# A change to a kernel

A Trainium2 kernel in raw Bass. Each change is traced through the code before it is run; then its result is given, and at the end why.

## The inputs

From the reference program:

~~~python
D_MODEL = 2048
BATCH = 1
SEQ = 256
DEPTH = 1
DEC_BATCH = 8
DEC_SEQ = 4
PAST_LEN = 1024
PAGE_SIZE = 128
MLSTM_HEADS = 8
MLSTM_DH = 128
MLSTM_W = MLSTM_HEADS * MLSTM_DH
MLSTM_CHUNK = 64
MOBA_HEADS = 8
MOBA_DH = 128
MOBA_W = MOBA_HEADS * MOBA_DH
MOBA_BLOCK = 256
MOBA_TOPK = 3
MOBA_QCHUNK = 32
N_MEM = 256
XATTN_HEADS = 4
XATTN_DH = 128
XATTN_W = XATTN_HEADS * XATTN_DH
D_FF = -(-8 * D_MODEL // (3 * 256)) * 256
NORM_EPS = 1e-6
IN_SPLITS = (MLSTM_W, MLSTM_W, MLSTM_W, MLSTM_W, 2 * MLSTM_HEADS, MOBA_W, MOBA_W, MOBA_W, D_MODEL, D_MODEL)
IN_WIDTH = sum(IN_SPLITS)
IN_OFFSETS = tuple(sum(IN_SPLITS[:i + 1]) for i in range(len(IN_SPLITS) - 1))
kernel_name = 'hybrid_mlstm_moba_xattn_decode_step'
~~~

The reference program's inputs, by name, type and shape:

~~~text
x_prompt: float32 [1, 256, 2048]
x_sample: float32 [8, 4, 2048]
cache_k: float32 [1, 80, 128, 8, 128]
cache_v: float32 [1, 80, 128, 8, 128]
cache_mem_k: float32 [1, 8, 256, 4, 128]
cache_mem_v: float32 [1, 8, 256, 4, 128]
state_C: float32 [1, 8, 8, 128, 128]
state_n: float32 [1, 8, 8, 128]
state_m: float32 [1, 8, 8]
page_table: int32 [8, 8]
mem_prompt: float32 [1, 256, 2048]
norm_mix: float32 [1, 2048]
w_in: float32 [1, 2048, 11280]
b_if: float32 [1, 16]
mh_gain: float32 [1, 1024]
w_proj_m: float32 [1, 1024, 2048]
w_proj_a: float32 [1, 1024, 2048]
w_out: float32 [1, 2048, 2048]
norm_xattn: float32 [1, 2048]
norm_mem: float32 [1, 2048]
w_xq: float32 [1, 2048, 512]
w_xk: float32 [1, 2048, 512]
w_xv: float32 [1, 2048, 512]
w_xo: float32 [1, 512, 2048]
norm_ffn: float32 [1, 2048]
w_ffn_gate: float32 [1, 2048, 5632]
w_ffn_up: float32 [1, 2048, 5632]
w_ffn_down: float32 [1, 5632, 2048]
norm_final: float32 [2048]
~~~

## The kernel

This version passes the check below. Parts that the changes do not touch are left out, as marked.

~~~python
import numpy as np
import concourse.bass as bass
from concourse import mybir
from contextlib import ExitStack
F32 = mybir.dt.float32
F32R = mybir.dt.float32r
I32 = mybir.dt.int32
ACT = mybir.ActivationFunctionType
ALU = mybir.AluOpType
AX = mybir.AxisListType.X
ds = bass.ds
P = 128
D = 2048
KT = D // P
TP, NB, TS = 256, 8, 4
NS = NB * TS
NT = TP + NS
H, DH = 8, 128
XH = 4
# ... lines 20 to 22 left out
MEM = 256
FH = FF // P // 2
FU = FH // 2
OWN = NS - TS
NEG = -1e30
EPS = 1e-6
SCALE = float(DH) ** -0.5
# ... lines 30 to 38 left out
def constants():
    at = np.arange(P)
# ... lines 41 to 70 left out
class Phase:
# ... lines 72 to 84 left out
    def slot(self, u):
        return self.slots[u]
# ... lines 87 to 94 left out
    def conv(self, i, c):
        return i * self.convs + (self.conv0 + c)
    def half(self, c):
        return (self.conv0 + c) % 2
    def bank(self, t):
        return (self.tile0 + t) % 2
    def evacs(self, i, t):
        return i * (self.tiles // 2) + (self.tile0 + t) // 2
def wait(eng, sem, value):
    if not (isinstance(value, int) and value <= 0):
        eng.wait_ge(sem, value)
# ... lines 106 to 111 left out
        self.eng, self.sem, self.base, self.k, self.i, self.per = eng, sem, 0, 0, 0, 0
# ... lines 113 to 120 left out
    def run(self, ins):
        ins.then_inc(self.sem, 1)
        self.k += 1
    def sync(self):
        self.eng.wait_ge(self.sem, self.i * self.per + (self.base + self.k))
def build(nc, a, o):
# ... lines 127 to 144 left out
    p_up, p_dn = [], []
# ... lines 146 to 149 left out
    with ctx:
        arena_at = (nc.sbuf_base + 31) // 32 * 32
        top = [arena_at]
        def at(name, shape, offset, dt=F32):
            return nc.alloc_sbuf_tensor_at(name, shape, dt, offset=offset)
        def put(name, shape, dt=F32):
            off = top[0]
            n = 4 * int(np.prod(shape[1:]))
            top[0] = off + (n + 31) // 32 * 32
            assert top[0] <= nc.sbuf_usable_end, (name, top[0])
            return at(name, shape, off, dt)
        def sem(name):
            return ctx.enter_context(nc.semaphore(name))
        raw = [put(f"raw{s}", [P, UNIT]) for s in range(SLOTS)]
# ... lines 164 to 170 stand in the diff
        gains = put("gains", [P, 88])
        bif = put("b_if", [16, 1])
        K = {}
        off = 0
        for name, w in CONST.items():
            K[name] = blob[:, off:off + w]
# ... lines 177 to 186 left out
        top[0] = free0
        first_scratch = norm_scratch(0, ("sq", "tmp", "ms", "r", "u"))
        top[0] = ha0
        htmp = put("m_htmp", [P, 2, NT])
        gT = at("m_gT", [16, NT], ha0)
        arow = at("m_arow", [H, 2, NT], ha0)
        gtok = put("m_gtok", [P, 3, 16])
        lf, btok, atok, m0tok, mt = [put(f"m_{n}", [P, 3, H]) for n in ("lf", "b", "a", "m0", "mt")]
        aT = put("m_aT", [H, NT])
# ... lines 196 to 213 left out
        top[0] = s0
# ... lines 215 to 224 left out
        top[0] = s0 + 4 * (2 * H * NS + H * P)
# ... lines 226 to 234 left out
        top[0] = s0
# ... lines 236 to 238 left out
        top[0] = s0
        memT = put("c_memT", [P, KT, MEM])
        behind = top[0]
        later_scratch = norm_scratch(1, ("sq", "tmp"))
        top[0] = free0
# ... lines 244 to 246 left out
        top[0] = s0
# ... lines 248 to 250 left out
        top[0] = free0
        xrow = at("c_rows", [P, 2, XH * DH], free0)
        xP, xPT = put("c_P", [P, XH, 2, MEM]), put("c_PT", [P, XH, 2 * MEM])
        octx = put("c_ctx", [P, XH, NT])
        ctxh, ctxl = put("c_ctx_hi", [P, XH, NT], F32R), put("c_ctx_lo", [P, XH, NT], F32R)
        xmx, xsm = put("c_max", [P, XH, 2]), put("c_sum", [P, XH, 2])
        smx, ssm = put("c_smax", [P, 2]), put("c_ssum", [P, 2])
        xKT = [put(f"c_KT{n}", [P, 4, P]) for n in range(2)]
        assert top[0] <= s0
        top[0] = behind
        xq = put("c_qT", [P, XH, NT])
        xDP, xPTs = put("c_Ps", [P, 2, MEM]), put("c_PTs", [P, 4, P])
        xqpad = put("c_qpad", [P, NB, XH * (NS + TS)])
        top[0] = free0
# ... lines 265 to 271 stand in the diff
        ML_DVE, MO_DVE = 38, 7
        sqb = X[:].rearrange("p h c -> p (h c)")[:, 0:768].rearrange("p (r h c) -> p r h c", r=3, h=2)
        def sems(prefix, names):
            return [sem(prefix + n) for n in names.split()]
        const_in, ones_set, params_in, outs = sems("", "const_in ones_set params_in small_outputs_stored")
        landed = [sem(f"raw_landed{s}") for s in range(SLOTS)]
        slot_read = [sem(f"slot_read{s}") for s in range(SLOTS)]
        hi_ready, gemm_done = sems("", "hi_ready gemm_done")
        evac_done = [sem(f"evac_done{b}") for b in range(2)]
        tp_done, tp_even, tp_odd, gains_t, gains_set = sems("", "tp_done tp_even_copied tp_odd_copied gains_transposed gains_set")
# ... lines 282 to 289 stand in the diff
            "w_ready qc_copied k_transposed k_copied glast_psum glast_exponents wend_ready sw_ready sw_transposed swt_copied "
            "tq_ready kw_ready vexp_ready numerators numerators_copied squares meansq rstd h_scaled "
            "h_transposed tmp_ready h_hi h_lo c_added cp_ready c_decayed c_in c_stored cp_stored v_transposed v_copied "
            "n_ready n_transposed n_out_ready")
        (a_s1, a_x, a_p, a_pn, a_ptr, a_ptc, a_pv, a_tmp, a_hi, a_lo, a_ktr, a_kc, a_vtr, a_vc, a_ks, a_vs, a_vcp) = sems(
            "a_", "scores x_ready p_ready p_scaled p_transposed pt_copied pv tmp_ready h_hi h_lo k_transposed k_copied "
            "v_transposed v_copied k_stored v_stored v_sample_copied")
        (d_tab, d_pg, d_q, d_tr, d_ss, d_kta, d_ktd, d_sc, d_sm, d_p, d_pn, d_ptr, d_ptc, d_pva, d_pvb, d_va, d_vb, d_ht, d_h,
         d_hi, d_lo) = sems("d_", "table_in pages_in q_ready k_transposed scores_done k_copied_even k_copied_odd scores_of_batch "
# ... lines 299 to 311 stand in the diff
            return raw[s][:].rearrange("p (k c) -> p k c", c=256)[:, :, j * P:(j + 1) * P]
        def like(half, src):
            k, c = src.shape[1:]
            return half[:].rearrange("p k c -> p (k c)")[:, 0:k * c].rearrange("p (k c) -> p k c", c=c)
        def tok3(bank):
            return bank[:, 0:384].rearrange("p (r c) -> p r c", c=P)
# ... lines 318 to 321 left out
        def _(sp):
            sp.dma_start(blob[:], a["blob"]).then_inc(const_in, 16)
            def load(ph, i, u, dst, src):
                s = ph.slot(u)
                hold(sp, slot_read[s], ph.reads(i, u))
                sp.dma_start(dst, src).then_inc(landed[s], 16)
# ... lines 328 to 403 left out
            for f in range(2):
                with sp.Fori(0, FH // 2) as i:
                    load(p_up[f], i, 0, full(p_up[f], 0), w_g[:, :, ds(i * 256 + f * FH * P, 256)])
                    load(p_up[f], i, 1, full(p_up[f], 1), w_u[:, :, ds(i * 256 + f * FH * P, 256)])
                with sp.Fori(0, 8) as i:
# ... lines 409 to 414 stand in the diff
            nc.gpsimd.memset(m0tok[:], 0.0).then_inc(m_zero, 1)
            for buf in (gtok, gm, wend, hs):
# ... lines 417 to 421 left out
            def load_c(i):
                for hh in range(2):
                    gp.dma_start(C0[:, hh, :, :], cs[:, ds(2 * i + hh, 1), :, :].rearrange("k h b v -> k (h b) v")).then_inc(m_c0in, 16)
# ... lines 425 to 441 left out
            gp.wait_ge(m_no, 2)
            gp.dma_start(o["m_prompt"].rearrange("l b h -> (l b) h"), mt[P - 1:P, 1, :]).then_inc(outs, 16)
            gp.dma_start(o["m_sample"].rearrange("l b h -> (l b) h"), mt[TS - 1:NS:TS, 2, :]).then_inc(outs, 16)
            gp.dma_start(o["n_sample"].rearrange("l b h d -> (l b h) d"), noutS[:]).then_inc(outs, 16)
            gp.dma_start(o["n_prompt"].rearrange("l b h d -> (l b h) d"), noutP[:]).then_inc(outs, 16)
            def store_kv(i, ready, stored, st, op, os_):
                hold(gp, ready, i + 1)
                for t in range(2):
                    gp.dma_start(op[0, 0, t * P:(t + 1) * P, ds(2 * i, 2), :], st[:, t, :, :]).then_inc(stored, 16)
                gp.dma_start(os_.rearrange("l b t h d -> (l b t) h d")[:, ds(2 * i, 2), :], st[0:NS, 2, :, :]).then_inc(stored, 16)
            with gp.Fori(0, 4) as i:
                store_kv(i, a_vc, a_vs, vst, o["v_prompt"], o["v_sample"])
                nc.gpsimd.tensor_copy(Vs[:, ds(2 * i, 2), :], vst[0:NS, 2, :, :]).then_inc(a_vcp, 1)
                store_kv(i, a_kc, a_ks, kst, o["k_prompt"], o["k_sample"])
            gp.wait_ge(c_kvc, 4)
# ... lines 457 to 470 stand in the diff
            gp.wait_ge(a_vs, 16 * 12)
            gp.wait_ge(outs, 64)
        @block.scalar
        def _(act):
            ac = Chain(act, ach)
            def hi(ph, i, u, c, src):
                act.wait_ge(landed[ph.slot(u)], ph.landed(i, u))
                wait(act, gemm_done, ph.conv(i, c - 1))
                nc.scalar.activation(like(wh[ph.half(c)], src), src, ACT.Copy).then_inc(hi_ready, 1)
            def norm(q, src, n):
                sq, _, nms, nr, nu = later_scratch if q else first_scratch
                for k in range(0, KT, 2):
                    wait(act, sq_used, KT * q + k - 3)
                    nc.scalar.activation(sq[:, k % 4, 0:n], src[:, k, :], ACT.Square).then_inc(sq_ready, 1)
                act.wait_ge(ms_ready, q + 1)
                nc.scalar.activation(nu[:, 0:n], nms[:, 0:n], ACT.Ln).then_inc(ln_ready, 1)
                act.wait_ge(ln_ready, q + 1)
                nc.scalar.activation(nr[:, 0:n], nu[:, 0:n], ACT.Exp, scale=-0.5).then_inc(r_ready, 1)
            def norm_hi(q, n, g_, dst):
                ntmp = (later_scratch if q else first_scratch)[1]
                act.wait_ge(nt_ready, 4 * q + g_ + 1)
                nc.scalar.activation(dst[:, 4 * g_:4 * g_ + 4, 0:n], ntmp[:, g_ % 2, :, 0:n], ACT.Copy).then_inc(nh_ready, 1)
            for n in (0, 2, 4, 6, 8):
                act.wait_ge(tp_done, n + 1)
                if n < 8:
                    t, k4 = n // 4, n % 4
                    nc.scalar.activation(xT[:, 4 * k4:4 * k4 + 4, t * P:(t + 1) * P],
                                         B[2 + n % 4][:].rearrange("p (k c) -> p k c", c=P), ACT.Copy).then_inc(tp_even, 1)
                else:
                    nc.scalar.activation(xT[:, :, TP:NT], B[2][:].rearrange("p (k c) -> p k c", c=NS), ACT.Copy).then_inc(tp_even, 1)
            act.wait_ge(tp_even, 5)
            act.wait_ge(tp_odd, 4)
            hi(p_gate, 0, 0, 0, gate_src)
            norm(0, xT, NT)
            for g_ in range(4):
                norm_hi(0, NT, g_, xh)
# ... lines 507 to 518 stand in the diff
                src = G[p_ml.bank(t)][:, 0:NT]
                if u == 3:
                    ins = nc.scalar.activation(mo[:, hh, :], src, ACT.Exp, scale=-1.0)
                else:
                    ins = nc.scalar.activation((mv, mq, mk)[u][:, hh, :], src, ACT.Copy, scale=SCALE if u == 2 else 1.0)
                ins.then_inc(evac_done[p_ml.bank(t)], 1)
            def ml_attn(p, j):
                if j == 0:
                    act.wait_ge(m_g, p + 1)
                    nc.scalar.activation(wprev[:], wprev[:], ACT.Exp).then_inc(m_em, 1)
                    nc.scalar.activation(emm[:], emm[:], ACT.Exp).then_inc(m_em, 1)
                    for hh in range(2):
                        nc.scalar.activation(X[:, hh, 0:P], X[:, hh, 0:P], ACT.Exp, bias=ng[:, 0, hh:hh + 1])
                        nc.scalar.activation(X[:, hh, P:384], X[:, hh, P:384], ACT.Exp, bias=ng[:, 1, hh:hh + 1])
                        nc.scalar.activation(X[0:32, hh, 384:416], X[0:32, hh, 384:416], ACT.Exp,
                                             bias=ng[0:32, 2, hh:hh + 1]).then_inc(m_w, 1)
# ... lines 535 to 584 left out
            def mo_evac(i, t):
# ... lines 586 to 588 left out
                scale = SCALE if u == 1 else 1.0
# ... lines 590 to 647 left out
            def a_copy(dst, src):
                return nc.scalar.activation(dst, src, ACT.Copy)
# ... lines 650 to 687 left out
            for n in (0, 2, 4, 6):
                act.wait_ge(tp_done, 9 + n + 1)
                t, k4 = n // 4, n % 4
# ... lines 691 to 712 left out
            for j in range(2, 8):
                mem_hi(j)
                mem_evac(j - 2)
                if j == 4:
                    act.wait_ge(evac_done[0], p_mem.evacs(0, (0 + p_mem.tile0) % 2))
                    act.wait_ge(evac_done[1], p_mem.evacs(0, (1 + p_mem.tile0) % 2))
# ... lines 719 to 726 left out
            for n in range(4):
                act.wait_ge(c_kvt, n + 1)
                a_copy((mVt, mKt)[n // 2][:, n % 2, :], B[2 + n][:]).then_inc(c_kvc, 1)
            for j in range(2, 6):
                if j < 4:
                    xq_hi(j)
# ... lines 733 to 754 stand in the diff
                hi(p_xo, 0, j // 2, j, xo_src(j))
            act.wait_ge(c_xo, 4)
            act.wait_ge(c_out, 64)
            hi(p_up[0], 0, 0, 0, src256(p_up[0].slot(0), 0))
            norm(3, xT, NT)
            for g_ in range(4):
                norm_hi(3, NT, g_, xh)
            def up_evac(f, i, t):
                ph = p_up[f]
                act.wait_ge(gemm_done, ph.conv(i, t + 1))
                a_copy(fg[:, t, :], G[ph.bank(t)][:, 0:NT])
                nc.scalar.activation(fe[:, t, :], G[ph.bank(t)][:, 0:NT], ACT.Exp, scale=-1.0).then_inc(evac_done[ph.bank(t)], 1)
            def up_hi(f, i):
                act.wait_ge(f_a, i * 2 + (2 + f * FH))
                a_copy(fah[:, ds(i * 2, 2), :], fa[:]).then_inc(f_hi, 1)
# ... lines 770 to 777 left out
            for f in range(2):
                up_body(f, 0, True)
                with act.Fori(1, FH // 2) as i:
                    up_body(f, i, False)
                def dn_hi(i, j):
                    hi(p_dn[f], i, j // 2, j, src256(p_dn[f].slot(j // 2), j % 2)[:, 0:FU])
                dn_hi(0, 0)
# ... lines 785 to 800 stand in the diff
            def lo(ph, i, u, c, src):
                dve.wait_ge(hi_ready, ph.conv(i, c + 1))
                nc.vector.tensor_tensor(like(wl[ph.half(c)], src), src, like(wh[ph.half(c)], src).bitcast(F32),
                                        ALU.subtract).then_inc(slot_read[ph.slot(u)], 1)
            def norm(q, src, n, lo_first=None):
                sq, _, nms, nr, nu = later_scratch if q else first_scratch
                for k in range(1, KT, 2):
                    wait(dve, sq_used, KT * q + k - 3)
                    nc.vector.tensor_tensor(sq[:, k % 4, 0:n], src[:, k, :], src[:, k, :], ALU.mult).then_inc(sq_odd, 1)
                if lo_first:
                    lo_first()
                dve.wait_ge(sq_used, KT * (q + 1))
                nc.vector.tensor_scalar(nms[:, 0:n], B[2][:, 0:n], 1.0 / D, EPS, ALU.mult, ALU.add).then_inc(ms_ready, 1)
                dve.wait_ge(r_ready, q + 1)
                dve.wait_ge(ms_ready, q + 1)
                dc.run(nc.vector.tensor_tensor(nu[:, 0:n], nr[:, 0:n], nr[:, 0:n], ALU.mult))
                dc.sync()
                dc.run(nc.vector.tensor_tensor(nu[:, 0:n], nu[:, 0:n], nms[:, 0:n], ALU.mult))
                dc.sync()
                dc.run(nc.vector.tensor_scalar(nu[:, 0:n], nu[:, 0:n], -0.5, 1.5, ALU.mult, ALU.add))
                dc.sync()
                dc.run(nc.vector.tensor_tensor(nr[:, 0:n], nr[:, 0:n], nu[:, 0:n], ALU.mult))
                dc.sync()
            def norm_x(q, src, gain, n, g_):
                _, ntmp, _, nr, _ = later_scratch if q else first_scratch
# ... lines 826 to 846 left out
            for n in (1, 3, 5, 7):
                dve.wait_ge(tp_done, n + 1)
                t, k4 = n // 4, n % 4
                nc.vector.tensor_copy(xT[:, 4 * k4:4 * k4 + 4, t * P:(t + 1) * P],
                                      B[2 + n % 4][:].rearrange("p (k c) -> p k c", c=P)).then_inc(tp_odd, 1)
            dve.wait_ge(gains_t, 1)
            nc.vector.tensor_copy(gains[:], B[6][:, 0:88]).then_inc(gains_set, 1)
            nc.vector.tensor_copy(n0T[:], B[7][:, 0:64]).then_inc(gains_set, 1)
            dve.wait_ge(gains_set, 2)
            dve.wait_ge(tp_even, 5)
# ... lines 857 to 880 stand in the diff
            nnv = nnew[:].rearrange("p (b h) -> p h b", h=H)
            def ml_arow(p):
                for hh in range(2):
                    nc.vector.tensor_scalar(arow[:, hh, :], aT[:], ident[0:H, ds(2 * p + hh, 1)], None, ALU.mult).then_inc(m_arow, 1)
            def vexp_of(hh):
                nc.vector.tensor_tensor(vexp[:], mV[0:32, 2, hh, 0:P].unsqueeze(1).broadcast_to([32, NB, P]),
                                        wsel[:, hh, :].unsqueeze(2).broadcast_to([32, NB, P]), ALU.mult).then_inc(m_vx, 1)
# ... lines 888 to 1149 left out
            def add_to_x(ph, i, t, conv, m):
                dve.wait_ge(gemm_done, ph.conv(i, conv + 1))
                nc.vector.tensor_tensor(xT[:, m, :], xT[:, m, :], G[ph.bank(t)][:, 0:NT].unsqueeze(1), ALU.add).then_inc(evac_done[ph.bank(t)], 1)
# ... lines 1153 to 1161 left out
            for n in (1, 3, 5, 7):
                dve.wait_ge(tp_done, 9 + n + 1)
                t, k4 = n // 4, n % 4
# ... lines 1165 to 1189 left out
            for j in range(2, 8):
                mem_lo(j)
                if j == 4:
                    for b in range(2):
                        dve.wait_ge(evac_done[b], p_mem.evacs(0, (b + p_mem.tile0) % 2))
                    norm(2, xT, NT)
                if j > 4:
                    norm_step(2, xT, 16, NT, j - 5, xh, xl)
            xq_lo(0)
            norm_step(2, xT, 16, NT, 3, xh, xl)
            for j in range(1, 4):
                xq_lo(j)
            for b in range(2):
# ... lines 1203 to 1209 stand in the diff
            nc.vector.tensor_copy(xqpad[:].rearrange("p b (h c) -> p b h c", c=NS + TS)[:, :, :, 0:TS],
# ... lines 1211 to 1232 stand in the diff
            for u in range(2):
                dve.wait_ge(c_spv, u + 1)
                nc.vector.tensor_copy(xrow[:, u, :], B[5 + u][:]).then_inc(c_st, 1)
            for u in range(2):
                dve.wait_ge(c_rows, u + 1)
                for h in range(XH):
                    last = nc.vector.tensor_copy(octx[:, h, TP + 16 * u:TP + 16 * u + 16].rearrange("p (b t) -> p b t", t=TS),
                                                 B[2 + u][:, h * P:(h + 1) * P].rearrange("p (b c) -> p b c", c=NS)[:, :, h * TS:(h + 1) * TS])
            last.then_inc(c_ctx, 1)
            dve.wait_ge(c_ctx, 3)
            dve.wait_ge(c_chi, 1)
            nc.vector.tensor_tensor(ctxl[:], octx[:], ctxh[:].bitcast(F32), ALU.subtract).then_inc(c_clo, 1)
            def xo_add(c):
                dve.wait_ge(gemm_done, p_xo.conv(0, c + 1))
# ... lines 1247 to 1285 left out
            for f in range(2):
# ... lines 1287 to 1293 left out
                lo(ph, 0, 0, 0, src256(ph.slot(0), 0)[:, 0:FU])
                up_mul(f, FH // 2 - 1, 1)
                up_lo(f, FH // 2 - 1)
                def dn_body(i, first):
                    for j in range(4):
                        if j or not first:
                            lo(ph, i, j // 2, j, src256(ph.slot(j // 2), j % 2)[:, 0:FU])
# ... lines 1301 to 1323 stand in the diff
            def tile(ph, i, u, c, t, n=NT, x_sem=None, x0=0, x=None):
                s, half, bank = ph.slot(u), ph.half(c), ph.bank(t)
                rh, rl = x or (xh, xl)
                pe.wait_ge(slot_read[s], ph.reads(i, u, c % 2 + 1))
                wait(pe, evac_done[bank], ph.evacs(i, t))
                for k in range(KT):
# ... lines 1330 to 1335 left out
                last.then_inc(gemm_done, 1)
            def norm(q, n):
                sq = (later_scratch if q else first_scratch)[0]
                for k in range(KT):
                    pe.wait_ge((sq_ready, sq_odd)[k % 2], KT // 2 * q + k // 2 + 1)
                    mm(B[2][:, 0:n], ones[:], sq[:, k % 4, 0:n], start=k == 0, stop=k == KT - 1).then_inc(sq_used, 1)
            def one(out, lhsT, rhs, start=True, stop=True):
                return mm(out, lhsT, rhs, start=start, stop=stop)
            def tr(out, src):
                n = src.shape[0]
                return nc.tensor.transpose(out, src, ident[0:n, 0:n])
            pe.wait_ge(const_in, 16)
            pe.wait_ge(ones_set, 1)
            for n in range(9):
                t, k4 = n // 4, n % 4
# ... lines 1351 to 1360 left out
                last.then_inc(tp_done, 1)
            pe.wait_ge(params_in, PARAMS)
            tr(B[6][:, 0:88], grow[:])
            tr(B[7][:, 0:64], n0raw[:]).then_inc(gains_t, 1)
            pe.drain().then_inc(slot_read[0], 1)
            pe.drain().then_inc(slot_read[1], 1)
            pe.wait_ge(tp_even, 5)
            norm(0, NT)
            tile(p_gate, 0, 0, 0, 0, x_sem=xn_ready)
            pe.wait_ge(evac_done[0], 1)
# ... lines 1371 to 1387 stand in the diff
                    tr(banks[hh][:, 0:P], src[:, hh, 0:P])
                    tr(banks[hh][:, P:2 * P], src[:, hh, P:TP])
                    last = tr(banks[hh][0:32, 2 * P:3 * P], src[:, hh, TP:NT])
                return last
            def ml_attn(p, j):
                if j == 0:
                    pe.wait_ge(evac_done[p_ml.bank(5)], p_ml.evacs(p, 5) + 1)
                    pe.wait_ge(evac_done[p_ml.bank(4)], p_ml.evacs(p, 4) + 1)
# ... lines 1396 to 1611 left out
            for n in range(8):
                t, k4 = n // 4, n % 4
# ... lines 1614 to 1628 left out
            for j in range(8):
                if j == 4:
                    pe.wait_ge(ms_ready, 2)
                    norm(2, NT)
                tile(p_mem, 0, j // 2, j, j, n=MEM, x_sem=None if j else xn_ready, x0=4, x=(mxh, mxl))
            for j in range(4):
                tile(p_xq, 0, j // 2, j, j, x_sem=None if j else xn_ready, x0=8)
                if j == 0:
                    for b in range(2):
                        pe.wait_ge(evac_done[b], p_xq.evacs(0, (b + p_xq.tile0) % 2))
                    for n in range(4):
                        for h in range(XH):
                            last = tr(B[2 + n][:, h * P:(h + 1) * P], (mvT, mkT)[n // 2][:, h, (n % 2) * P:(n % 2 + 1) * P])
                        last.then_inc(c_kvt, 1)
            pe.wait_ge(c_kvc, 4)
            for b in range(2):
                pe.wait_ge(evac_done[b], p_up[0].evacs(0, (b + p_up[0].tile0) % 2))
# ... lines 1646 to 1652 stand in the diff
            def xscore(n, m, kt):
                b, c = n // 2, n // 8 * MEM + (n % 2) * P
                return one(B[6][b % 4 * NS:b % 4 * NS + NS, c:c + P], xqpad[:, b, m * NS:(m + 1) * NS], kt, start=m == 0, stop=m == XH - 1)
# ... lines 1656 to 1681 stand in the diff
                pe.wait_ge(landed[s], p_xv.landed(0, u))
                for b in range(4):
                    for m in range(2):
                        c = (2 * b + m) * XH * DH
                        last = one(B[5 + u][b * NS:(b + 1) * NS, :], xPTs[:, 2 * u + m, b * NS:(b + 1) * NS], raw[s][:, c:c + XH * DH],
                                   start=m == 0, stop=m == 1)
                last.then_inc(slot_read[s], 1)
                pe.drain().then_inc(c_spv, 1)
            for u in range(2):
                pe.wait_ge(c_st, u + 1)
                for h in range(XH):
                    last = tr(B[2 + u][:, h * P:(h + 1) * P], xrow[:, u, h * P:(h + 1) * P])
                last.then_inc(c_rows, 1)
            pe.wait_ge(c_clo, 1)
            for c in range(4):
# ... lines 1697 to 1701 left out
                for m in range(4):
                    out = B[4 * (c % 2) + m][:, 0:NT]
                    for k in range(XH):
                        cols = slice(m * P, (m + 1) * P)
# ... lines 1706 to 1711 left out
            for f in range(2):
# ... lines 1713 to 1720 left out
                def dn_tile(i, j, first):
                    u, t, half = j // 2, j % 2, ph.half(j)
                    if first and j % 2 == 0:
                        pe.wait_ge(f_lo, f * (FH // 2) + (FU // 2 + 1, FH // 2)[u])
                    pe.wait_ge(slot_read[ph.slot(u)], ph.reads(i, u, t + 1))
                    if u == 0:
                        pe.wait_ge(evac_done[ph.bank(t)], ph.evacs(i, t))
                    out = G[ph.bank(t)][:, 0:NT]
                    for k in range(FU):
                        kk = u * FU + k
                        mm(out, wh[half][:, k, :], fah[:, kk, :], start=kk == 0, stop=False)
                        mm(out, wh[half][:, k, :], fal[:, kk, :], start=False, stop=False)
                        last = mm(out, wl[half][:, k, :], fah[:, kk, :], start=False, stop=kk == FH - 1)
# ... lines 1734 to 1753 stand in the diff
    mem_k_prompt=(1, 1, MEM, XH, DH), mem_v_prompt=(1, 1, MEM, XH, DH),
    k_sample=(1, NB, TS, H, DH), v_sample=(1, NB, TS, H, DH), C_sample=(1, NB, H, DH, DH),
    n_sample=(1, NB, H, DH), m_sample=(1, NB, H))
# ... lines 1757 to 1771 left out
~~~

## The check

Each version is built for the chip and then run in the instruction-level simulator with its race detector on. The run must end, and the outputs must be finite and agree with the reference within bounds. A version can fail by a data race, a semaphore race, a deadlock, NaN or inf, wrong values, a read of memory that it has not written, or a refusal by the build. The simulator fills memory that was never written with NaN and refuses most reads of bytes that still belong to an earlier tile.

## Change 1, to the kernel above

~~~diff
--- before.py
+++ after.py
@@ -164,7 +164,9 @@
         wh = [put(f"w_hi{s}", [P, KT, P], F32R) for s in range(2)]
         wl = [put(f"w_lo{s}", [P, KT, P], F32R) for s in range(2)]
         xT = put("xT", [P, KT, NT])
+        xn_at = top[0]
         xh, xl = put("xn_hi", [P, KT, NT], F32R), put("xn_lo", [P, KT, NT], F32R)
+        xn_end = top[0]
         blob = put("consts", [P, CW])
         ones = put("ones", [P, P])
         grow = put("gain_rows", [88, P])
@@ -265,7 +267,11 @@
         fah, fal = put("f_hi", [P, FH, NT], F32R), put("f_lo", [P, FH, NT], F32R)
         fg, fe, fa = [put(f"f_{n}", [P, 2, NT]) for n in ("g", "e", "a")]
         assert top[0] <= nc.sbuf_usable_end
-        yout = at("y_tok", [P, 3, D], arena_at)
+        top[0] = xn_at
+        yout, gbc = put("y_tok", [P, 3, D]), put("y_gain", [P, D])
+        ytile = put("y_tile", [P, 2, NT])
+        yss, yms, yr, yu = put("y_ss", [P, 3, 8]), put("y_ms", [P, 3]), put("y_r", [P, 3]), put("y_u", [P, 3])
+        assert top[0] <= xn_end
         B = [ctx.enter_context(nc.psum_tensor(f"bank{b}", [P, 512], F32)) for b in range(8)]
         G = B[0:2]
         PARAMS = 16 * 13
@@ -282,8 +288,8 @@
         sq_ready, sq_odd, sq_used, ms_ready, ln_ready, r_ready, nt_ready, nh_ready, xn_ready = sems(
             "norm_", "sq_even_ready sq_odd_ready sq_used ms_ready ln_ready r_ready tmp_ready hi_ready xn_ready")
         dch, ach, pch = sems("", "dve_order act_order pool_order")
-        g_t, g_tok, g_abs, g_lf, g_cum, g_a, g_aT, g_aTs = sems(
-            "gate_", "transposed tokens softplus lf cumsum a aT aT_copied")
+        g_step = sem("gate_step_done")
+        g_t, g_tok, g_abs, g_lf, g_cum, g_a, g_aT, g_aTs = range(1, 9)
         (m_mem, m_zero, m_arow, m_s1, m_g, m_em, m_w, m_qc, m_ktr, m_kc, m_gl, m_gls, m_we, m_sw, m_s2, m_swt, m_tq, m_kw,
          m_vx, m_s3, m_hs, m_sq, m_ms, m_sc, m_hsr, m_s4, m_tmp, m_hi, m_lo, m_cadd, m_cp, m_cdec, m_c0in, m_c0s,
          m_cps, m_vtr, m_vc, m_n, m_nt, m_no) = sems("m_", "buffers_set m0_zeroed arow scores g_ready em_ready "
@@ -299,13 +305,14 @@
             "exponents_ready p_ready p_scaled p_transposed pt_copied pv_first_heads pv_last_heads "
             "h_rows_first h_rows_last h_transposed h_ready h_hi h_lo")
         x_p, x_pe, x_uhi, x_ulo = sems("x_", "products products_read u_hi u_lo")
-        (c_kvt, c_kvc, c_out, c_s, c_x, c_p, c_pn, c_ptr, c_ptc, c_pv,
-         c_sc, c_st, c_rows, c_sx, c_sp, c_spn, c_spt, c_spc, c_spv, c_ctx, c_chi, c_clo, c_xo) = sems("c_",
-            "kv_transposed kv_copied kv_stored scores x_ready p_ready p_scaled p_transposed "
-            "pt_copied pv s_scores_done s_h_rows s_h_transposed s_x_ready "
-            "s_p_ready s_p_scaled s_p_transposed s_pt_copied s_pv ctx_ready ctx_hi ctx_lo xo_added")
+        (c_kvt, c_kvc, c_out, c_step, c_pv, c_sc, c_st, c_rows, c_sstep, c_spv, c_ctx, c_chi, c_clo, c_xo) = sems("c_",
+            "kv_transposed kv_copied kv_stored prompt_step_done pv s_scores_done s_h_rows s_h_transposed sample_step_done "
+            "s_pv ctx_ready ctx_hi ctx_lo xo_added")
+        c_s, c_x, c_p, c_pn, c_ptr, c_ptc = range(1, 7)
+        c_sx, c_sp, c_spn, c_spt, c_spc = range(1, 6)
         f_a, f_hi, f_lo = sems("f_", "a_ready hi lo")
-        y_r, y_out = sems("y_", "rows_ready stored")
+        y_gain, y_x, y_t, y_ev, y_sq, y_ms, y_ln, y_r, y_dve, y_act, y_out = sems("y_",
+            "gain_in tile_ready tile_transposed tile_copied tile_squared ms_ready ln_ready r_ready rows_by_dve rows_by_act stored")
         block = ctx.enter_context(nc.Block())
         w_in = a["w_in"].rearrange("l (t p) n -> p (l t) n", p=P)
         def src256(s, j):
@@ -409,6 +416,14 @@
                     for u in range(2):
                         k0 = f * FH + u * FU
                         load(p_dn[f], i, u, full(p_dn[f], u)[:, 0:FU], w_d[:, k0:k0 + FU, ds(i * 256, 256)])
+            yp = o["y_prompt"].rearrange("b (t p) d -> (b t) p d", p=P)
+            for t, q, ready, at_least in ((0, 0, y_dve, 1), (1, 0, y_act, 1), (0, 1, y_dve, 2), (1, 1, y_act, 2),
+                                                         (2, 0, y_dve, 3), (2, 1, y_dve, 4)):
+                cols = slice(q * (D // 2), (q + 1) * (D // 2))
+                sp.wait_ge(ready, at_least)
+                dst = yp[t] if t < 2 else o["y_sample"].rearrange("b t d -> (b t) d")
+                sp.dma_start(dst[:, cols], yout[0:(P, P, NS)[t], t, cols]).then_inc(y_out, 16)
+            sp.wait_ge(y_out, 96)
         @block.gpsimd
         def _(gp):
             nc.gpsimd.memset(ones[:], 1.0).then_inc(ones_set, 1)
@@ -457,14 +472,9 @@
             for st, name in ((mVt, "mem_v_prompt"), (mKt, "mem_k_prompt")):
                 for t in range(2):
                     gp.dma_start(o[name][0, 0, t * P:(t + 1) * P].rearrange("t h d -> t (h d)"), st[:, t, :]).then_inc(c_out, 16)
-            yp = o["y_prompt"].rearrange("b (t p) d -> (b t) p d", p=P)
-            for t in range(3):
-                gp.wait_ge(tp_even, 9 + 2 * t + 2)
-                gp.wait_ge(tp_odd, 8 + 2 * t + 2)
-                dst = yp[t] if t < 2 else o["y_sample"].rearrange("b t d -> (b t) d")
-                gp.dma_start(dst, yout[0:(P, P, NS)[t], t, :]).then_inc(y_out, 16)
+            gp.wait_ge(gemm_done, p_dn[1].conv(0, 0))
+            gp.dma_start(gbc[:], a["norm_final"].partition_broadcast(P)).then_inc(y_gain, 16)
             gp.wait_ge(c_out, 64)
-            gp.wait_ge(y_out, 48)
             gp.wait_ge(m_c0s, 128)
             gp.wait_ge(m_cps, 64)
             gp.wait_ge(a_ks, 16 * 12)
@@ -507,12 +517,12 @@
             act.wait_ge(params_in, PARAMS)
             act.wait_ge(gemm_done, 1)
             nc.scalar.activation(gT[:], G[0][0:16, 0:NT], ACT.Identity, bias=bif[:]).then_inc(evac_done[0], 1)
-            act.wait_ge(g_tok, 1)
+            act.wait_ge(g_step, g_tok)
             ac.run(nc.scalar.activation(lf[:], gtok[:, :, H:2 * H], ACT.Abs))
             ac.sync()
             ac.run(nc.scalar.activation(lf[:], lf[:], ACT.Exp, scale=-1.0))
             ac.sync()
-            nc.scalar.activation(lf[:], lf[:], ACT.Ln, bias=1.0).then_inc(g_abs, 1)
+            nc.scalar.activation(lf[:], lf[:], ACT.Ln, bias=1.0).then_inc(g_step, 1)
             def ml_evac(i, t):
                 u, hh = t // 2, t % 2
                 act.wait_ge(gemm_done, p_ml.conv(i, t + 1))
@@ -733,22 +743,22 @@
                 t = j - 2
                 act.wait_ge(gemm_done, p_xq.conv(0, t + 1))
                 nc.scalar.activation(xq[:, t, :], G[p_xq.bank(t)][:, 0:NT], ACT.Copy, scale=SCALE).then_inc(evac_done[p_xq.bank(t)], 1)
-            act.wait_ge(c_x, 1)
+            act.wait_ge(c_step, c_x)
             for h in range(XH):
                 for r in range(2):
                     last = nc.scalar.activation(xP[:, h, r, :], xP[:, h, r, :], ACT.Exp, bias=xmx[:, h, r:r + 1], accum_out=xsm[:, h, r:r + 1])
-            last.then_inc(c_p, 1)
+            last.then_inc(c_step, 1)
             k_copies(xKT, d_tr, d_ss, d_kta, 128, 0, 0, a_copy)
-            act.wait_ge(c_ptr, 1)
+            act.wait_ge(c_step, c_ptr)
             for h in range(XH):
                 last = a_copy(xPT[:, h, :], B[2 + h][:])
-            last.then_inc(c_ptc, 1)
-            act.wait_ge(c_sx, 1)
+            last.then_inc(c_step, 1)
+            act.wait_ge(c_sstep, c_sx)
             for u in range(2):
                 last = nc.scalar.activation(xDP[:, u, :], xDP[:, u, :], ACT.Exp, bias=smx[:, u:u + 1], accum_out=ssm[:, u:u + 1])
-            last.then_inc(c_sp, 1)
-            act.wait_ge(c_spt, 1)
-            a_copy(xPTs[:], B[2][:].rearrange("p (m c) -> p m c", c=P)).then_inc(c_spc, 1)
+            last.then_inc(c_sstep, 1)
+            act.wait_ge(c_sstep, c_spt)
+            a_copy(xPTs[:], B[2][:].rearrange("p (m c) -> p m c", c=P)).then_inc(c_sstep, 1)
             act.wait_ge(c_ctx, 3)
             a_copy(ctxh[:], octx[:]).then_inc(c_chi, 1)
             for j in range(4):
@@ -785,16 +795,36 @@
                 up_hi(f, FH // 2 - 1)
                 for j in range(1, 4):
                     dn_hi(0, j)
-                with act.Fori(1, 8) as i:
-                    for j in range(4):
-                        dn_hi(i, j)
-            act.wait_ge(evac_done[p_dn[1].bank(0)], p_dn[1].evacs(8, 0))
-            act.wait_ge(evac_done[p_dn[1].bank(1)], p_dn[1].evacs(8, 1))
-            norm(4, xT, NT)
-            for n in range(0, 12, 2):
-                act.wait_ge(tp_done, 17 + n + 1)
-                rows_ = (P, P, NS)[n // 4]
-                a_copy(yout[0:rows_, n // 4, (n % 4) * 512:(n % 4) * 512 + 512], B[2 + n % 4][0:rows_, :]).then_inc(tp_even, 1)
+                if f == 0:
+                    with act.Fori(1, 8) as i:
+                        for j in range(4):
+                            dn_hi(i, j)
+            def y_square(i):
+                wait(act, y_sq, i)
+                for t in range(3):
+                    act.wait_ge(y_ev, 3 * i + (t + 1))
+                    rows_ = (P, P, NS)[t]
+                    last = nc.scalar.activation(B[5 + t][0:rows_, 0:256], B[2 + t][0:rows_, 0:256], ACT.Square,
+                                                accum_out=yss[0:rows_, t, ds(i, 1)])
+                last.then_inc(y_sq, 1)
+            for j in range(4):
+                dn_hi(1, j)
+            with act.Fori(2, 8) as i:
+                for j in range(4):
+                    dn_hi(i, j)
+                    if j == 1:
+                        y_square(i - 2)
+            y_square(6)
+            y_square(7)
+            act.wait_ge(y_ms, 1)
+            nc.scalar.activation(yu[:], yms[:], ACT.Ln).then_inc(y_ln, 1)
+            act.wait_ge(y_ln, 1)
+            nc.scalar.activation(yr[:], yu[:], ACT.Exp, scale=-0.5).then_inc(y_r, 1)
+            act.wait_ge(y_r, 2)
+            act.wait_ge(y_ev, 24)
+            for q in range(2):
+                cols = slice(q * (D // 2), (q + 1) * (D // 2))
+                nc.scalar.activation(yout[:, 1, cols], yout[:, 1, cols], ACT.Copy, scale=yr[:, 1:2]).then_inc(y_act, 1)
         @block.vector
         def _(dve):
             dc = Chain(dve, dch)
@@ -857,24 +887,24 @@
             dve.wait_ge(tp_odd, 4)
             norm(0, xT, NT, lambda: lo(p_gate, 0, 0, 0, gate_src))
             norm_apply(0, xT, 0, NT)
-            dve.wait_ge(g_t, 1)
+            dve.wait_ge(g_step, g_t)
             dve.wait_ge(m_mem, 1)
             dc.run(nc.vector.tensor_copy(gtok[:, 0:2, :], B[3][:, 0:32].rearrange("p (r c) -> p r c", c=16)))
-            nc.vector.tensor_copy(gtok[0:32, 2, :], B[3][0:32, 32:48]).then_inc(g_tok, 1)
-            dve.wait_ge(g_tok, 1)
-            dve.wait_ge(g_abs, 1)
+            nc.vector.tensor_copy(gtok[0:32, 2, :], B[3][0:32, 32:48]).then_inc(g_step, 1)
+            dve.wait_ge(g_step, g_tok)
+            dve.wait_ge(g_step, g_abs)
             dc.sync()
-            nc.vector.scalar_tensor_tensor(lf[:], gtok[:, :, H:2 * H], 0.0, lf[:], ALU.min, ALU.subtract).then_inc(g_lf, 1)
+            nc.vector.scalar_tensor_tensor(lf[:], gtok[:, :, H:2 * H], 0.0, lf[:], ALU.min, ALU.subtract).then_inc(g_step, 1)
             dc.run(nc.vector.memset(btok[:], 0.0))
             dc.sync()
-            dve.wait_ge(g_cum, 1)
+            dve.wait_ge(g_step, g_cum)
             dc.run(nc.vector.tensor_copy(btok[:, 0:2, :], B[4][:, 0:16].rearrange("p (r c) -> p r c", c=H)))
             dc.run(nc.vector.tensor_copy(btok[0:32, 2, :], B[4][0:32, 16:24]))
             dc.sync()
-            nc.vector.tensor_tensor(atok[:], gtok[:, :, 0:H], btok[:], ALU.subtract).then_inc(g_a, 1)
-            dve.wait_ge(g_aT, 1)
-            nc.vector.tensor_copy(aT[:], B[5][0:H, 0:NT]).then_inc(g_aTs, 1)
-            dve.wait_ge(g_aTs, 1)
+            nc.vector.tensor_tensor(atok[:], gtok[:, :, 0:H], btok[:], ALU.subtract).then_inc(g_step, 1)
+            dve.wait_ge(g_step, g_aT)
+            nc.vector.tensor_copy(aT[:], B[5][0:H, 0:NT]).then_inc(g_step, 1)
+            dve.wait_ge(g_step, g_aTs)
             dve.wait_ge(params_in, PARAMS)
             m0v = m0bc[:].rearrange("p (b h) -> p h b", h=H)
             n0v = n0T[:].rearrange("p (b h) -> p h b", h=H)
@@ -1203,7 +1233,7 @@
                 dve.wait_ge(evac_done[b], p_up[0].evacs(0, (b + p_up[0].tile0) % 2))
             dc.run(nc.vector.memset(xqpad[:], 0.0))
             dc.sync()
-            dve.wait_ge(c_s, 1)
+            dve.wait_ge(c_step, c_s)
             for h in range(XH):
                 dc.run(nc.vector.tensor_copy(xP[:, h, :, :], B[2 + h][:].rearrange("p (r c) -> p r c", c=MEM)))
             dc.sync()
@@ -1211,22 +1241,22 @@
                                   xq[:, :, TP:NT].rearrange("p h (b t) -> p b h t", t=TS)).then_inc(d_q, 1)
             dc.run(nc.vector.reduce_max(xmx[:], xP[:], AX))
             dc.sync()
-            nc.vector.tensor_scalar(xmx[:], xmx[:], -1.0, None, ALU.mult).then_inc(c_x, 1)
+            nc.vector.tensor_scalar(xmx[:], xmx[:], -1.0, None, ALU.mult).then_inc(c_step, 1)
             k_copies(xKT, d_tr, d_ss, d_ktd, 128, 0)
-            dve.wait_ge(c_p, 1)
+            dve.wait_ge(c_step, c_p)
             dc.run(nc.vector.reciprocal(xsm[:], xsm[:]))
             dc.sync()
-            nc.vector.tensor_tensor(xP[:], xP[:], xsm[:].unsqueeze(3).broadcast_to([P, XH, 2, MEM]), ALU.mult).then_inc(c_pn, 1)
+            nc.vector.tensor_tensor(xP[:], xP[:], xsm[:].unsqueeze(3).broadcast_to([P, XH, 2, MEM]), ALU.mult).then_inc(c_step, 1)
             dve.wait_ge(c_sc, 1)
             dc.run(nc.vector.tensor_copy(xDP[:], B[6][:].rearrange("p (u c) -> p u c", c=MEM)))
             dc.sync()
             dc.run(nc.vector.reduce_max(smx[:], xDP[:], AX))
             dc.sync()
-            nc.vector.tensor_scalar(smx[:], smx[:], -1.0, None, ALU.mult).then_inc(c_sx, 1)
-            dve.wait_ge(c_sp, 1)
+            nc.vector.tensor_scalar(smx[:], smx[:], -1.0, None, ALU.mult).then_inc(c_sstep, 1)
+            dve.wait_ge(c_sstep, c_sp)
             dc.run(nc.vector.reciprocal(ssm[:], ssm[:]))
             dc.sync()
-            nc.vector.tensor_tensor(xDP[:], xDP[:], ssm[:].unsqueeze(2).broadcast_to([P, 2, MEM]), ALU.mult).then_inc(c_spn, 1)
+            nc.vector.tensor_tensor(xDP[:], xDP[:], ssm[:].unsqueeze(2).broadcast_to([P, 2, MEM]), ALU.mult).then_inc(c_sstep, 1)
             for q in range(2):
                 dve.wait_ge(c_pv, q + 1)
                 nc.vector.tensor_copy(octx[:, 2 * q:2 * q + 2, 0:TP], B[6 + q][:].rearrange("p (h c) -> p h c", c=TP)).then_inc(c_ctx, 1)
@@ -1301,23 +1331,61 @@
                         if j < 2 and not first:
                             add_to_x(ph, i - 1, j, j + 2, ds(i * 2 + (j - 2), 1))
                 dn_body(0, True)
-                with dve.Fori(1, 8) as i:
-                    dn_body(i, False)
-                add_to_x(ph, 7, 0, 2, ds(14, 1))
                 if f == 0:
+                    with dve.Fori(1, 8) as i:
+                        dn_body(i, False)
+                    add_to_x(ph, 7, 0, 2, ds(14, 1))
                     lo(p_up[1], 0, 0, 0, src256(p_up[1].slot(0), 0))
-                add_to_x(ph, 7, 1, 3, ds(15, 1))
+                    add_to_x(ph, 7, 1, 3, ds(15, 1))
                 dve.wait_ge(f_lo, (f + 1) * (FH // 2))
-            dve.wait_ge(evac_done[p_dn[1].bank(0)], p_dn[1].evacs(8, 0))
-            dve.wait_ge(evac_done[p_dn[1].bank(1)], p_dn[1].evacs(8, 1))
-            norm(4, xT, NT)
-            nr = later_scratch[3]
-            for k in range(KT):
-                nc.vector.scalar_tensor_tensor(xT[:, k, :], xT[:, k, :], gains[:, 64 + k:65 + k], nr[:], ALU.mult, ALU.mult).then_inc(y_r, 1)
-            for n in range(1, 12, 2):
-                dve.wait_ge(tp_done, 17 + n + 1)
-                rows_ = (P, P, NS)[n // 4]
-                nc.vector.tensor_copy(yout[0:rows_, n // 4, (n % 4) * 512:(n % 4) * 512 + 512], B[2 + n % 4][0:rows_, :]).then_inc(tp_odd, 1)
+            def y_tile(i, j):
+                dve.wait_ge(gemm_done, ph.conv(i, j + 3))
+                wait(dve, y_t, i)
+                nc.vector.tensor_tensor(ytile[:, j:j + 1, :], xT[:, ds(i * 2 + j, 1), :], G[ph.bank(j + 2)][:, 0:NT].unsqueeze(1),
+                                        ALU.add).then_inc(y_x, 1)
+                nc.vector.engine_nop().then_inc(evac_done[ph.bank(j + 2)], 1)
+            def y_copy(i):
+                dve.wait_ge(y_t, i + 1)
+                for t in range(3):
+                    rows_ = (P, P, NS)[t]
+                    nc.vector.tensor_tensor(yout[0:rows_, t, ds(i * 256, 256)], B[2 + t][0:rows_, 0:256],
+                                            gbc[0:rows_, ds(i * 256, 256)], ALU.mult).then_inc(y_ev, 1)
+            def y_body(i, copy):
+                for j in range(4):
+                    lo(ph, i, j // 2, j, src256(ph.slot(j // 2), j % 2)[:, 0:FU])
+                    if j < 2:
+                        y_tile(i - 1, j)
+                    if copy and j == 1:
+                        y_copy(i - 2)
+            dve.wait_ge(gemm_done, ph.conv(0, 0))
+            nc.vector.memset(yss[:], 0.0)
+            y_body(1, False)
+            dve.wait_ge(y_gain, 16)
+            with dve.Fori(2, 8) as i:
+                y_body(i, True)
+            y_copy(6)
+            y_tile(7, 0)
+            y_tile(7, 1)
+            y_copy(7)
+            dve.wait_ge(y_sq, 8)
+            dc.run(nc.vector.reduce_sum(yms[:], yss[:], AX))
+            dc.sync()
+            nc.vector.tensor_scalar(yms[:], yms[:], 1.0 / D, EPS, ALU.mult, ALU.add).then_inc(y_ms, 1)
+            dve.wait_ge(y_r, 1)
+            dc.run(nc.vector.tensor_tensor(yu[:], yr[:], yr[:], ALU.mult))
+            dc.sync()
+            dc.run(nc.vector.tensor_tensor(yu[:], yu[:], yms[:], ALU.mult))
+            dc.sync()
+            dc.run(nc.vector.tensor_scalar(yu[:], yu[:], -0.5, 1.5, ALU.mult, ALU.add))
+            dc.sync()
+            nc.vector.tensor_tensor(yr[:], yr[:], yu[:], ALU.mult).then_inc(y_r, 1)
+            dve.wait_ge(y_r, 2)
+            dve.wait_ge(y_ev, 24)
+            for t in (0, 2):
+                for q in range(2):
+                    rows_, cols = (P, P, NS)[t], slice(q * (D // 2), (q + 1) * (D // 2))
+                    nc.vector.tensor_scalar(yout[0:rows_, t, cols], yout[0:rows_, t, cols], yr[0:rows_, t:t + 1], None,
+                                            ALU.mult).then_inc(y_dve, 1)
         @block.tensor
         def _(pe):
             mm = nc.tensor.matmul
@@ -1371,17 +1439,17 @@
             pe.wait_ge(m_mem, 1)
             tr(B[3][:, 0:16], gT[:, 0:P])
             tr(B[3][:, 16:32], gT[:, P:TP])
-            tr(B[3][0:32, 32:48], gT[:, TP:NT]).then_inc(g_t, 1)
-            pe.wait_ge(g_lf, 1)
+            tr(B[3][0:32, 32:48], gT[:, TP:NT]).then_inc(g_step, 1)
+            pe.wait_ge(g_step, g_lf)
             one(B[4][:, 0:8], K["tri"], lf[:, 0, :])
             one(B[4][:, 8:16], ones[:], lf[:, 0, :], stop=False)
             one(B[4][:, 8:16], K["tri"], lf[:, 1, :], start=False)
-            one(B[4][0:32, 16:24], K["tris"][0:32], lf[0:32, 2, :]).then_inc(g_cum, 1)
-            pe.wait_ge(g_a, 1)
+            one(B[4][0:32, 16:24], K["tris"][0:32], lf[0:32, 2, :]).then_inc(g_step, 1)
+            pe.wait_ge(g_step, g_a)
             tr(B[5][0:8, 0:P], atok[:, 0, :])
             tr(B[5][0:8, P:TP], atok[:, 1, :])
-            tr(B[5][0:8, TP:NT], atok[0:32, 2, :]).then_inc(g_aT, 1)
-            pe.wait_ge(g_aTs, 1)
+            tr(B[5][0:8, TP:NT], atok[0:32, 2, :]).then_inc(g_step, 1)
+            pe.wait_ge(g_step, g_aTs)
             n0v = n0T[:].rearrange("p (b h) -> p h b", h=H)
             def rows(banks, src, n):
                 for hh in range(2):
@@ -1646,7 +1714,7 @@
             for h in range(XH):
                 for r in range(2):
                     last = one(B[2 + h][:, r * MEM:(r + 1) * MEM], xq[:, h, r * P:(r + 1) * P], mkT[:, h, :])
-            last.then_inc(c_s, 1)
+            last.then_inc(c_step, 1)
             def xsrc(n, m):
                 c = (n % 8) * XH * DH + m * DH
                 return raw[p_xk.slot(n // 8)][:, c:c + DH]
@@ -1656,26 +1724,26 @@
             pe.wait_ge(d_q, NB + 1)
             k_scores(p_xk, 0, 0, xKT, 128, xsrc, xscore)
             pe.drain().then_inc(c_sc, 1)
-            pe.wait_ge(c_pn, 1)
+            pe.wait_ge(c_step, c_pn)
             for h in range(XH):
                 for m in range(2):
                     for r in range(2):
                         last = tr(B[2 + h][:, m * MEM + r * P:m * MEM + (r + 1) * P], xP[:, h, r, m * P:(m + 1) * P])
-            last.then_inc(c_ptr, 1)
-            pe.wait_ge(c_ptc, 1)
-            pe.wait_ge(c_sx, 1)
+            last.then_inc(c_step, 1)
+            pe.wait_ge(c_step, c_ptc)
+            pe.wait_ge(c_sstep, c_sx)
             for h in range(XH):
                 for m in range(2):
                     last = one(B[6 + h // 2][:, (h % 2) * TP:(h % 2 + 1) * TP], mVt[:, m, h * P:(h + 1) * P], xPT[:, h, m * MEM:(m + 1) * MEM],
                                start=m == 0, stop=m == 1)
                 if h % 2:
                     last.then_inc(c_pv, 1)
-            pe.wait_ge(c_spn, 1)
+            pe.wait_ge(c_sstep, c_spn)
             for u in range(2):
                 for m in range(2):
                     last = tr(B[2][:, (2 * u + m) * P:(2 * u + m + 1) * P], xDP[:, u, m * P:(m + 1) * P])
-            last.then_inc(c_spt, 1)
-            pe.wait_ge(c_spc, 1)
+            last.then_inc(c_sstep, 1)
+            pe.wait_ge(c_sstep, c_spc)
             pe.wait_ge(c_ctx, 2)
             for u in range(2):
                 s = p_xv.slot(u)
@@ -1734,20 +1802,28 @@
                     last.then_inc(gemm_done, 1)
                 for j in range(4):
                     dn_tile(0, j, True)
-                with pe.Fori(1, 8) as i:
-                    for j in range(4):
-                        dn_tile(i, j, False)
-            norm(4, NT)
-            for n in range(12):
-                t, k4 = n // 4, n % 4
-                if t == 0:
-                    pe.wait_ge(y_r, 4 * k4 + 4)
-                if n >= 4:
-                    pe.wait_ge((tp_even, tp_odd)[n % 2], (9, 8)[n % 2] + (n - 4) // 2 + 1)
-                for k in range(4):
-                    rows_ = (P, P, NS)[t]
-                    last = tr(B[2 + n % 4][0:rows_, k * P:(k + 1) * P], xT[:, 4 * k4 + k, t * P:t * P + rows_])
-                last.then_inc(tp_done, 1)
+                if f == 0:
+                    with pe.Fori(1, 8) as i:
+                        for j in range(4):
+                            dn_tile(i, j, False)
+            def y_transpose(i):
+                pe.wait_ge(y_x, 2 * i + 2)
+                wait(pe, y_ev, 3 * i)
+                wait(pe, y_sq, i)
+                for j in range(2):
+                    for t in range(3):
+                        rows_ = (P, P, NS)[t]
+                        last = tr(B[2 + t][0:rows_, j * P:(j + 1) * P], ytile[:, j, t * P:t * P + rows_])
+                last.then_inc(y_t, 1)
+            def y_body(i):
+                for j in range(4):
+                    dn_tile(i, j, False)
+                    if j == 2:
+                        y_transpose(i - 1)
+            y_body(1)
+            with pe.Fori(2, 8) as i:
+                y_body(i)
+            y_transpose(7)
 OUTS = dict(
     y_prompt=(1, TP, D), y_sample=(NB, TS, D), k_prompt=(1, 1, TP, H, DH), v_prompt=(1, 1, TP, H, DH),
     C_prompt=(1, 1, H, DH, DH), n_prompt=(1, 1, H, DH), m_prompt=(1, 1, H),
~~~

### Trace

1. Hunks in order.
   - xn_at and xn_end bracket xh/xl. yout, gbc, ytile, yss, yms, yr and yu are put there; yout leaves arena_at.
   - Eight gate semaphores become g_step with targets 1..8. The c_ prompt steps become c_step 1..6, the c_ sample steps c_sstep 1..5. Nine y_ semaphores are added.
   - SP gains six output DMAs; gpsimd loses three and gains the gbc load.
   - ACT, DVE and PE get the renamed waits.
   - Final norm(4) goes away. p_dn[1] trips 1..7 are interleaved with y_tile (DVE), y_transpose (PE, banks 2–4), y_copy (DVE) and y_square (ACT, banks 5–7 as output).

2. Space. xh and xl are 16*288*4 = 18432 bytes each, 36864 together. The new tensors are yout 24576, gbc 8192 (32768), ytile 2304 (35072), yss 96 (35168), then three padded 32-byte tensors: 35264. `assert top[0] <= xn_end` holds with 1600 bytes left.

3. Do the new tensors overwrite xh/xl still being read? The last readers are p_up[1] tiles. gbc waits `gemm_done, p_dn[1].conv(0, 0)`, which is conv0, the count of all `gemm_done` increments before p_dn[1]. The yss memset waits for the same count, and ytile waits for more. Down tiles read wh, wl, fah and fal, not xh/xl. Closed by those waits.

4. g_step as a chain. PE transposes make 1; DVE waits 1 and makes 2; ACT waits 2 and its Ln makes 3; DVE waits 3, makes 4; PE waits 4, makes 5; DVE waits 5, makes 6; PE waits 6, makes 7; DVE waits 7, makes 8; PE waits 8. Each increment is behind a wait for the previous value, so no other increment can meet a wait early.

5. c_step: PE scores 1, DVE xmx 2, ACT exp 3, DVE scaled 4, PE transposes 5, ACT copy 6. Each maker waits on the preceding value. c_sstep: DVE smx 1, ACT 2, DVE 3, PE 4, ACT 5. PE waits c_sstep 1, then 3, then makes 4. Both are single files. Semaphore count changes by -7 for gates, -9 for c_, +9 for y_, so it falls.

6. Tile arithmetic of p_dn. j=0,1 are u=0 for t=0,1; j=2,3 finish them. y_tile(i, j) waits `ph.conv(i, j + 3)`: 3 for t=0, 4 for t=1, the same as add_to_x with conv j+2. bank(j + 2) equals bank(j) modulo 2. G is one PSUM operand, xT is SBUF; shapes are all [P,1,288].

7. Is xT complete when y_tile(0) reads it? The last f=0 writes are add_to_x(ph,7,0/1), with evac_done increments. Later PE tiles wait on those counts, and y_tile waits on their gemm_done, so the same-engine read is ordered through PE.

8. Is evac_done truthful? The add signals y_x; `nc.vector.engine_nop().then_inc(evac_done...)` releases the bank. The Trainium skill's VectorE page says ENGINE_NOP does reach the engine, unlike a sequencer NOP; its PSUM page calls the VectorE queue strict FIFO and warns only about trailing sequencer nops. The increment therefore follows the add's turn in the datapath. The count stays one per tile, as with add_to_x. This is the least ordinary new line.

9. First trip. DVE y_body(1): lo(1,0), y_tile(0,0), lo(1,1), y_tile(0,1), lo(1,2), lo(1,3). PE dn_tile(1,0) needs lo(1,0) and evac of (0,0); dn_tile(1,1) likewise; after dn_tile(1,2), y_transpose(0) needs y_x 2, already coming. y_t becomes 1. ACT issues dn_hi(1,0..3), with no square. No cycle.

10. Middle trip i=4. DVE, after y_tile(3,1), runs y_copy(2), needing y_t 3; PE made that as y_transpose(2) in its body 3, whose waits were y_x 6, y_ev 6 and y_sq 2. y_ev 6 is copies 0,1, the latter in DVE body 3 at j=1; y_sq 2 is square(1), ACT body 3 after dn_hi(3,1). ACT square(1) holds back dn_hi(3,2), but what it needs, copy(1), depends on y_transpose(1) in PE body 2 and on lo(3,1), whose hi was already issued. y_tile(3,0) needs y_t 3, the same value. No cycle.

11. Last trip. PE body 7 runs y_transpose(6): y_x 14, y_ev 18, y_sq 6, from copy(5) and square(5) in bodies 7. DVE then y_copy(6) to y_ev 21, y_tile(7,0/1) to y_x 16. ACT square(6) makes y_sq 7. PE y_transpose(7) makes y_t 8; copy(7) makes y_ev 24; square(7) makes y_sq 8. All counts match the final waits.

12. Banks 2–4 with two readers: ACT waits `y_ev, 3 * i + (t + 1)`, so it reads bank 2+t after DVE has. PE rewrites only at y_ev 3i and y_sq i. Banks 5–7 are ACT's alone here, and `wait(act, y_sq, i)` orders successive squares. The dn sums sit in banks 0 and 1, so transposes cannot clear their bits; the skill's PSUM page limits a clear to one bank.

13. ytile reuse: y_tile(i) waits y_t i, so y_transpose(i-1) has read it. Transpose shapes: ytile[:, j, rows] is [128, rows], output [rows, 128] at column j*128.

14. Never-written bytes? yss is memset whole, so t=2 partitions 32–127 are 0, yms is EPS there, Ln is finite. ACT's first yss write follows y_ev increments issued by DVE after the memset. gbc is awaited by `y_gain, 16` before the first copy. yout rows for t=2 are only 0:32, in copy, scaling and store alike.

15. Values. Squares are taken of the transposed x without gain, summed over 8 × 256 = 2048 columns, divided by D plus EPS; yout is x times gain, then scaled by r. Removed norm did the same, Newton step included. yr: ACT makes y_r 1, DVE refines and makes 2, both then scale. yms read follows y_ms through ACT to y_r.

16. Stores. y_dve order is (0,0),(0,1),(2,0),(2,1), matching thresholds 1..4; y_act is 1,2 for t=1. Six DMAs give y_out 96, waited by SP. gpsimd's old y_out wait goes with its stores.

17. How norm_final is shaped is in omitted lines; a flat [2048] vector broadcasts to [128, 2048]. No printed line contradicts that.

18. No fault stands. The riskiest access is the reuse of banks 0/1 after engine_nop, closed by VectorE's in-order queue; next is gbc over xl, closed by the gemm_done wait. The forecast is a pass.

Verdict before the run: it passes the check (chance of passing: 83 in 100).

### Result

The version passed the check. It also gave the right result on a Trainium2 chip.

## Why change 1 passed

A near version failed with a data race:

~~~text
PsumBankConflict: PSUM bank conflict (core 0): Activation READ(bank2) and the earlier DVE READ(bank2) both use PSUM bank 2, partitions 0-31, and nothing orders them: the earlier instruction is DVE instruction #1443 and engine Activation is only synchronized with DVE instructions through #1442.
Prior Instruction I-4156 : DVE TensorTensor wait:S[y_tile_transposed]>=7 out=[dt.float32@y_tok_186_set+1536:[[6144, 128], [1, 256]]] in=[dt.float32@bank2_set:[[512, 128], [1, 256]], dt.float32@y_gain_187_set+1536:[[2048, 128], [1, 256]]] op=AluOpType.mult 
[cut]
~~~

From that version to this one (the hunks that bear on the fault; 4 others are left out):

~~~diff
--- before.py
+++ after.py
@@ -801,7 +801,7 @@
                             dn_hi(i, j)
             def y_square(i):
-                act.wait_ge(y_t, i + 1)
                 wait(act, y_sq, i)
                 for t in range(3):
+                    act.wait_ge(y_ev, 3 * i + (t + 1))
                     rows_ = (P, P, NS)[t]
                     last = nc.scalar.activation(B[5 + t][0:rows_, 0:256], B[2 + t][0:rows_, 0:256], ACT.Square,
@@ -1349,7 +1349,6 @@
                 for t in range(3):
                     rows_ = (P, P, NS)[t]
-                    last = nc.vector.tensor_tensor(yout[0:rows_, t, ds(i * 256, 256)], B[2 + t][0:rows_, 0:256],
-                                                   gbc[0:rows_, ds(i * 256, 256)], ALU.mult)
-                last.then_inc(y_ev, 1)
+                    nc.vector.tensor_tensor(yout[0:rows_, t, ds(i * 256, 256)], B[2 + t][0:rows_, 0:256],
+                                            gbc[0:rows_, ds(i * 256, 256)], ALU.mult).then_inc(y_ev, 1)
             def y_body(i, copy):
                 for j in range(4):
@@ -1810,5 +1809,5 @@
             def y_transpose(i):
                 pe.wait_ge(y_x, 2 * i + 2)
-                wait(pe, y_ev, i)
+                wait(pe, y_ev, 3 * i)
                 wait(pe, y_sq, i)
                 for j in range(2):
~~~

The easiest place to break is banks 2 to 4, which hold the transposed tile. PE writes them, DVE reads them in `y_copy`, and ACT reads them in `y_square`. Two reads are enough to collide: the PSUM skill page counts ScalarE-read against VectorE-read on one bank and quadrant as a collision. So ordering both readers after PE is not enough; they must be ordered against each other.

This version does that tile by tile. Each DVE multiply ends in `.then_inc(y_ev, 1)`, and ACT waits `act.wait_ge(y_ev, 3 * i + (t + 1))` before squaring bank 2+t. PE rewrites the banks only after `wait(pe, y_ev, 3 * i)` and `wait(pe, y_sq, i)`.

The near version had ACT wait `y_t, i + 1`, the event that also releases DVE. Its message names the pair: a DVE TensorTensor waiting for y_tile_transposed at 7, writing y_tok at element 1536, which is `y_copy(6)` for t=0 (6 × 256), and an Activation read of bank2. ACT was synchronized only through DVE #1442, one instruction short of that read, #1443. There `y_ev` rose once per copy, on the last tile, so it could not release ACT bank by bank. The simulator and a chip run both passed for this version; no chip run of the near version is shown.

The trace in hindsight. The forecast was right. Step 12 decided it: it found two readers on banks 2 to 4 and closed them with `y_ev, 3 * i + (t + 1)`, the line whose absence the near version's message shows. Recounted: 35264 of 36864 bytes used, 1600 left; `y_ev` reaches 24, `y_sq` 8, `y_x` 16, `y_out` 96. The order argument in step 8 rests on FIFO and `engine_nop` reaching the engine, and step 18 ranked it riskiest, though the two-reader bank was the sharper risk. The result settles step 17, which rested on left-out lines: the `norm_final` broadcast builds and gives right values.

To carry over. When a change lets ScalarE and VectorE both read one PSUM bank and quadrant, check that one engine's read is ordered after the other's, since a shared wait on the producer alone leaves a read-against-read conflict.
